# Layer-norm-1 output handed to the FFN as token-major bf16 in DRAM and transposed on load by DMA, replacing TensorE transposes

A Trainium2 kernel in raw Bass for eight cores, reviewed for correctness before it was run.

## The reference

~~~python
import jax, jax.numpy as jnp
from jax import lax
import numpy as np
D_MODEL = 2048
BATCH = 4
SEQ = 4096
DEPTH = 1
HEAD_DIM = 64
ATTN_WIDTH = D_MODEL // 2
CONV_WIDTH_CH = D_MODEL - ATTN_WIDTH
N_Q_HEADS = ATTN_WIDTH // HEAD_DIM
N_KV_HEADS = 4
GROUP = N_Q_HEADS // N_KV_HEADS
KV_WIDTH = N_KV_HEADS * HEAD_DIM
N_CONV_GROUPS = CONV_WIDTH_CH // HEAD_DIM
CONV_WIDTH = 3
WINDOW = 128
ROT_DIM = HEAD_DIM // 4
ROPE_THETA = 500000.0
D_FF = ((8 * D_MODEL // 3 + 255) // 256) * 256
IN_WIDTH = ATTN_WIDTH + 2 * KV_WIDTH + 3 * CONV_WIDTH_CH
SPLITS = [ATTN_WIDTH,
          ATTN_WIDTH + KV_WIDTH,
          ATTN_WIDTH + 2 * KV_WIDTH,
          ATTN_WIDTH + 2 * KV_WIDTH + CONV_WIDTH_CH,
          ATTN_WIDTH + 2 * KV_WIDTH + 2 * CONV_WIDTH_CH]
ATTN_SCALE = HEAD_DIM ** -0.5
DEEPNORM_ALPHA = (2 * DEPTH) ** 0.25
DEEPNORM_BETA = (8 * DEPTH) ** -0.25
LN_EPS = 1e-5
RMS_EPS = 1e-6
kernel_name = "hymba_conv_swa_sink_deepnorm_layer"
def _layer_norm(x, g, b):
    xf = x.astype(jnp.float32)
    mu = jnp.mean(xf, axis=-1, keepdims=True)
    var = jnp.mean(jnp.square(xf - mu), axis=-1, keepdims=True)
    y = (xf - mu) * lax.rsqrt(var + LN_EPS)
    return (y * g.astype(jnp.float32) + b.astype(jnp.float32)).astype(x.dtype)
def _rms_norm(x, g):
    xf = x.astype(jnp.float32)
    y = xf * lax.rsqrt(jnp.mean(jnp.square(xf), axis=-1, keepdims=True) + RMS_EPS)
    return (y * g.astype(jnp.float32)).astype(x.dtype)
def _partial_rope(t, positions):
    inv_freq = ROPE_THETA ** (-jnp.arange(0, ROT_DIM, 2, dtype=jnp.float32) / ROT_DIM)
    ang = positions.astype(jnp.float32)[..., None] * inv_freq
    cos = jnp.cos(ang)[:, :, None, :]
    sin = jnp.sin(ang)[:, :, None, :]
    tr = t[..., :ROT_DIM].astype(jnp.float32)
    t1, t2 = tr[..., :ROT_DIM // 2], tr[..., ROT_DIM // 2:]
    rot = jnp.concatenate([t1 * cos - t2 * sin, t2 * cos + t1 * sin], axis=-1).astype(t.dtype)
    return jnp.concatenate([rot, t[..., ROT_DIM:]], axis=-1)
def _sliding_window_attention(q, k, v, sinks):
    b, s = q.shape[0], q.shape[1]
    nb = s // WINDOW
    qb = q.reshape(b, nb, WINDOW, N_KV_HEADS, GROUP, HEAD_DIM)
    kb = k.reshape(b, nb, WINDOW, N_KV_HEADS, HEAD_DIM)
    vb = v.reshape(b, nb, WINDOW, N_KV_HEADS, HEAD_DIM)
    def with_prev(t):
        prev = jnp.concatenate([jnp.zeros_like(t[:, :1]), t[:, :-1]], axis=1)
        return jnp.concatenate([prev, t], axis=2)
    kk, vv = with_prev(kb), with_prev(vb)
    scores = jnp.einsum('bnqhgd,bnkhd->bnhgqk', qb, kk,
                        preferred_element_type=jnp.float32) * ATTN_SCALE
    qi = jnp.arange(WINDOW)[:, None]
    kj = jnp.arange(2 * WINDOW)[None, :]
    rel = qi + WINDOW - kj
    band = (rel >= 0) & (rel < WINDOW)
    first_block = (jnp.arange(nb) == 0)[:, None, None]
    valid = band[None] & ~(first_block & (kj < WINDOW)[None])
    scores = jnp.where(valid[None, :, None, None], scores, -jnp.inf)
    sink_col = jnp.broadcast_to(
        sinks.astype(jnp.float32).reshape(N_KV_HEADS, GROUP)[None, None, :, :, None, None],
        scores.shape[:-1] + (1,))
    probs = jax.nn.softmax(jnp.concatenate([scores, sink_col], axis=-1), axis=-1)[..., :-1]
    out = jnp.einsum('bnhgqk,bnkhd->bnqhgd', probs.astype(v.dtype), vv)
    return out.reshape(b, s, N_Q_HEADS * HEAD_DIM)
def _short_gated_conv(c_gate, b_gate, u, conv_w):
    z = c_gate * u
    s = z.shape[1]
    zp = jnp.pad(z, ((0, 0), (CONV_WIDTH - 1, 0), (0, 0)))
    y = conv_w[0] * zp[:, 0:s] + conv_w[1] * zp[:, 1:s + 1] + conv_w[2] * zp[:, 2:s + 2]
    return b_gate * y
def setup_inputs(seed: int = 0) -> dict:
    key = jax.random.key(seed)
    ks = jax.random.split(key, 16)
    f32 = jnp.float32
    x = jax.random.normal(ks[0], (BATCH, SEQ, D_MODEL), f32)
    offset = jax.random.randint(ks[1], (BATCH, 1), 0, 1024, dtype=jnp.int32)
    positions = (offset + jnp.arange(SEQ, dtype=jnp.int32)[None, :]).astype(jnp.int32)
    w_in = jax.random.normal(ks[2], (DEPTH, D_MODEL, IN_WIDTH), f32) * D_MODEL ** -0.5
    conv_w = jax.random.normal(ks[3], (DEPTH, CONV_WIDTH, CONV_WIDTH_CH), f32) * CONV_WIDTH ** -0.5
    sinks = jax.random.normal(ks[4], (DEPTH, N_Q_HEADS), f32) * 0.5
    g_attn = 1.0 + 0.02 * jax.random.normal(ks[5], (DEPTH, ATTN_WIDTH), f32)
    g_conv = 1.0 + 0.02 * jax.random.normal(ks[6], (DEPTH, CONV_WIDTH_CH), f32)
    w_out = jax.random.normal(ks[7], (DEPTH, D_MODEL, D_MODEL), f32) * (DEEPNORM_BETA * D_MODEL ** -0.5)
    ln1_g = 1.0 + 0.02 * jax.random.normal(ks[8], (DEPTH, D_MODEL), f32)
    ln1_b = 0.02 * jax.random.normal(ks[9], (DEPTH, D_MODEL), f32)
    w_gate = jax.random.normal(ks[10], (DEPTH, D_MODEL, D_FF), f32) * D_MODEL ** -0.5
    w_up = jax.random.normal(ks[11], (DEPTH, D_MODEL, D_FF), f32) * D_MODEL ** -0.5
    w_down = jax.random.normal(ks[12], (DEPTH, D_FF, D_MODEL), f32) * (DEEPNORM_BETA * D_FF ** -0.5)
    ln2_g = 1.0 + 0.02 * jax.random.normal(ks[13], (DEPTH, D_MODEL), f32)
    ln2_b = 0.02 * jax.random.normal(ks[14], (DEPTH, D_MODEL), f32)
    return {"x": x, "positions": positions, "w_in": w_in, "conv_w": conv_w,
            "sinks": sinks, "g_attn": g_attn, "g_conv": g_conv, "w_out": w_out,
            "ln1_g": ln1_g, "ln1_b": ln1_b, "w_gate": w_gate, "w_up": w_up,
            "w_down": w_down, "ln2_g": ln2_g, "ln2_b": ln2_b}
def reference(x, positions, w_in, conv_w, sinks, g_attn, g_conv, w_out,
              ln1_g, ln1_b, w_gate, w_up, w_down, ln2_g, ln2_b):
    b, s, _ = x.shape
    h = x
    for l in range(DEPTH):
        proj = h @ w_in[l]
        q, k, v, c_gate, b_gate, u = jnp.split(proj, SPLITS, axis=-1)
        q = _partial_rope(q.reshape(b, s, N_Q_HEADS, HEAD_DIM), positions)
        k = _partial_rope(k.reshape(b, s, N_KV_HEADS, HEAD_DIM), positions)
        v = v.reshape(b, s, N_KV_HEADS, HEAD_DIM)
        attn = _sliding_window_attention(q, k, v, sinks[l])
        conv = _short_gated_conv(c_gate, b_gate, u, conv_w[l])
        mixed = jnp.concatenate([_rms_norm(attn, g_attn[l]), _rms_norm(conv, g_conv[l])], axis=-1)
        mix_out = mixed @ w_out[l]
        h = _layer_norm(DEEPNORM_ALPHA * h + mix_out, ln1_g[l], ln1_b[l])
        ffn = (jax.nn.silu(h @ w_gate[l]) * (h @ w_up[l])) @ w_down[l]
        h = _layer_norm(DEEPNORM_ALPHA * h + ffn, ln2_g[l], ln2_b[l])
    return h
~~~

## The kernel before

This version passed the check below.

~~~python
import numpy as np
import ml_dtypes
import concourse.bass as bass
import concourse.mybir as mybir
from concourse.bass_utils import run_bass_kernel_spmd
F32 = mybir.dt.float32
BF16 = mybir.dt.bfloat16
I32 = mybir.dt.int32
U8 = mybir.dt.uint8
ALU = mybir.AluOpType
AF = mybir.ActivationFunctionType
AX = mybir.AxisListType
D = 2048
DFF = 5632
NTILE = 17
TOK = NTILE * 128
ALPHA = 2.0 ** 0.25
ATTN_SCALE = 0.125
LN_EPS = 1e-5
RMS_EPS = 1e-6
TWO_PI = 6.283185307179586
C1 = 6.28125
C2 = float(np.float32(TWO_PI - C1))
C3 = float(np.float32(TWO_PI - C1 - C2))
NWS = 3
GRAN = 256
def _dsize(dt):
    return {F32: 4, BF16: 2, I32: 4, U8: 1}[dt]
class Op:
    __slots__ = ("eng", "fn", "r", "w", "dma", "inc", "seq")
    def __init__(self, eng, fn, r, w, dma):
        self.eng, self.fn, self.r, self.w, self.dma = eng, fn, r, w, dma
        self.inc = False
        self.seq = 0
class Prog:
    def __init__(self, nc):
        self.nc = nc
        self.ops = []
        self.E = {"pe": nc.tensor, "act": nc.scalar, "dve": nc.vector, "pool": nc.gpsimd, "sp": nc.sync}
    def add(self, eng, fn, r=(), w=(), dma=None):
        rk, wk = {}, {}
        for x in r:
            for k in (x.res if isinstance(x, View) else (x,)):
                rk[k] = True
                if isinstance(k, tuple) and k[0] == "ps":
                    wk[k] = True
        for x in w:
            for k in (x.res if isinstance(x, View) else (x,)):
                wk[k] = True
        self.ops.append(Op(eng, fn, tuple(rk), tuple(wk), dma))
    def emit(self, final_wait_eng="sp"):
        nc, ops = self.nc, self.ops
        n = len(ops)
        last_w, rd_eng, rd_dma = {}, {}, {}
        need = [None] * n
        for i, op in enumerate(ops):
            d = {}
            for k in op.r:
                j = last_w.get(k)
                if j is not None:
                    d[j] = True
            for k in op.w:
                j = last_w.get(k)
                if j is not None:
                    d[j] = True
                for j in rd_eng.get(k, {}).values():
                    d[j] = True
                for j in rd_dma.get(k, ()):
                    d[j] = True
            d.pop(i, None)
            for k in op.r:
                if op.dma is not None:
                    rd_dma.setdefault(k, []).append(i)
                else:
                    rd_eng.setdefault(k, {})[op.eng] = i
            for k in op.w:
                last_w[k] = i
                rd_eng[k] = {}
                rd_dma[k] = []
            lst = []
            for j in d:
                pj = ops[j]
                if pj.dma is None and pj.eng == op.eng and op.eng == "pe":
                    continue
                lst.append(j)
                if pj.dma is None:
                    pj.inc = True
            need[i] = lst
        cnt = {}
        for op in ops:
            if op.dma is not None:
                key = ("dma", op.dma)
                cnt[key] = cnt.get(key, 0) + 16
                op.seq = cnt[key]
            elif op.inc:
                cnt[op.eng] = cnt.get(op.eng, 0) + 1
                op.seq = cnt[op.eng]
        for k, v in cnt.items():
            assert v < 32000, (k, v)
        sems = {}
        def sem_of(op):
            key = ("dma", op.dma) if op.dma is not None else op.eng
            if key not in sems:
                sems[key] = nc.alloc_semaphore(f"s{len(sems)}")
            return sems[key]
        waited = {e: {} for e in self.E}
        nwait = 0
        for i, op in enumerate(ops):
            e = self.E[op.eng]
            wl = {}
            for j in need[i]:
                pj = ops[j]
                s = sem_of(pj)
                if pj.seq > wl.get(s, 0):
                    wl[s] = pj.seq
            for s, v in wl.items():
                if waited[op.eng].get(s, 0) < v:
                    e.wait_ge(s, v)
                    waited[op.eng][s] = v
                    nwait += 1
            ins = op.fn(e)
            if op.dma is not None:
                ins.then_inc(sem_of(op), 16)
            elif op.inc:
                ins.then_inc(sem_of(op), 1)
        fe = self.E[final_wait_eng]
        for key, v in cnt.items():
            if isinstance(key, tuple) and key[0] == "dma":
                fe.wait_ge(sems[key], v)
        self.stats = dict(n_ops=n, n_wait=nwait, n_sems=len(sems))
class View:
    __slots__ = ("ap", "res")
    def __init__(self, ap, res):
        self.ap, self.res = ap, res
def build():
    nc = bass.Bass("TRN2", target_bir_lowering=False)
    pr = Prog(nc)
    def din(name, shape, dt):
        return nc.dram_tensor(name, list(shape), dt, kind="ExternalInput")
    x_c = din("x_c", [TOK, D], F32)
    xT_c = din("xT_c", [NTILE, 128, 2048], F32)
    pos_c = din("pos_c", [128, NTILE], I32)
    w_qkv = din("w_qkv", [3, 128, 8192], F32)
    w_cbu = din("w_cbu", [8, 128, 6144], F32)
    w_out = din("w_out", [4, 128, 8192], F32)
    w_gu = din("w_gu", [22, 128, 8192], F32)
    w_down = din("w_down", [4, 4, 128, 5632], F32)
    cf_d = din("cf", [128, 64], F32)
    gattn_d = din("gattn", [1, 1024], F32)
    ln1g_d = din("ln1g", [1, D], F32)
    ln1b_d = din("ln1b", [1, D], F32)
    ln2g_d = din("ln2g", [1, D], F32)
    ln2b_d = din("ln2b", [1, D], F32)
    ident_d = din("ident", [128, 128], BF16)
    mask_d = din("masks", [128, 512], BF16)
    out_c = nc.dram_tensor("out_c", [2048, D], F32, kind="ExternalOutput")
    h1_d = nc.dram_tensor("h1_scr", [2048, D], F32, kind="Internal")
    h1T_d = nc.dram_tensor("h1T_scr", [4, 128, 8192], BF16, kind="Internal")
    total = int(nc.sbuf_bytes_remaining) - 64
    slab = nc.alloc_sbuf_tensor("slab", [128, total], U8)
    base = int(nc.lookup_mloc(slab).addr)
    addr = {}
    class Region:
        def __init__(self, lo, hi):
            self.o, self.hi = lo, hi
        def sb(self, name, free, dt):
            al = GRAN if free * _dsize(dt) >= 1024 else 32
            self.o = (self.o + al - 1) // al * al
            h = nc.alloc_sbuf_tensor_at(name, [128, free], dt, offset=base + self.o)
            addr[id(h)] = (self.o, _dsize(dt))
            self.o += free * _dsize(dt)
            assert self.o <= self.hi, (name, self.o, self.hi)
            return h
    R = Region(0, total)
    ident = R.sb("ident", 128, BF16)
    small = R.sb("small", 224, F32)
    wsl = [R.sb(f"w{i}", 8192, BF16) for i in range(NWS)]
    body = R.o
    A = Region(body, total)
    KT = A.sb("KT", 2 * 640, BF16)
    Vt = A.sb("Vt", 5 * 260, BF16)
    xT = A.sb("xT", 4 * 2048, BF16)
    ktok = [A.sb(f"ktok{i}", 256, BF16) for i in range(4)]
    ropeA = [A.sb(f"ropeA{i}", 128, F32) for i in range(2)]
    ropeB = [A.sb(f"ropeB{i}", 128, F32) for i in range(2)]
    gattn = A.sb("gattn", 1024, F32)
    masks = A.sb("masks", 512, BF16)
    cosT = A.sb("cosT", NTILE * 8, F32)
    snT = A.sb("snT", NTILE * 16, F32)
    zh = A.sb("zh", 16, F32)
    xhz = A.sb("xhz", 32, BF16)
    expsink = A.sb("expsink", 16, F32)
    A.o = max(A.o, body + 4 * 8192)
    wsl.append(A.sb("w3", 8192, BF16))
    qtok = [A.sb(f"qtok{i}", 1024, BF16) for i in range(4)]
    qT = A.sb("qT", 8 * 512, BF16)
    mT = A.sb("mT", 16 * 512, BF16)
    ones = A.sb("ones", 128, BF16)
    cf = A.sb("cf", 64, F32)
    junk = A.sb("junk", 512, BF16)
    lngb = A.sb("lngb", 2 * 2048, F32)
    xpA = A.sb("xpA", 2048, F32)
    at_ = lambda t: Region(addr[id(t)][0], total)
    xpQ = at_(qtok[0]).sb("xpQ", 2048, F32)
    assert addr[id(qtok[3])][0] == addr[id(qtok[0])][0] + 3 * 2048
    xpT = at_(qT).sb("xpT", 2048, F32)
    h1Ts = [at_(xpA).sb("h1Ts0", 8 * 512, BF16), Region(addr[id(mT)][0] + 8192, total).sb("h1Ts1", 8 * 512, BF16)]
    s_lo = A.o
    rows = [A.sb(f"rows{i}", 2048, F32) for i in range(4)]
    b_lo = A.o
    h1b = [A.sb(f"h1b{i}", 2048, BF16) for i in range(2)]
    xpB = at_(h1b[0]).sb("xpB", 2048, F32)
    S = Region(s_lo, b_lo)
    atok = [S.sb(f"atok{i}", 1024, F32) for i in range(2)]
    pT = [S.sb(f"pT{i}", 1024, BF16) for i in range(4)]
    mtok = [S.sb(f"mtok{i}", 1024, BF16) for i in range(2)]
    ybuf = [S.sb(f"y{i}", 512, F32) for i in range(2)]
    sq = [S.sb(f"sq{i}", 512, BF16) for i in range(2)]
    rstd_c = S.sb("rstd_c", 512, F32)
    obuf = [S.sb(f"ob{i}", 512, F32) for i in range(2)]
    S = Region(b_lo, total)
    usb = S.sb("usb", 512, F32)
    zc = [S.sb(f"zc{i}", 514, F32) for i in range(2)]
    S.o = max(S.o, b_lo + 8192)
    obuf += [S.sb(f"ob{i}", 512, F32) for i in range(2, 8)]
    s_hi = S.o
    xTh = Region(s_hi - 4096, s_hi).sb("xTh", 2048, BF16)
    P0 = Region(s_lo, b_lo)
    posi = P0.sb("posi", NTILE, I32)
    posf = P0.sb("posf", NTILE, F32)
    NA = NTILE * 8
    alo, ang, kf, rr, rc, mm_ = [P0.sb(n, NA, F32) for n in ("alo", "ang", "kf", "rr", "rc", "mm_")]
    ki = P0.sb("ki", NA, I32)
    F = Region(body, total)
    h1T = F.sb("h1T", 2 * 8192, BF16)
    assert F.o <= addr[id(wsl[3])][0]
    sg = F.sb("sg", 512, F32)
    actT = F.sb("actT", 22 * 1024, BF16)
    lngb2 = F.sb("lngb2", 2 * 2048, F32)
    rows2 = [F.sb(f"rowsf{i}", 2048, F32) for i in range(8)]
    ps = nc.alloc_psum_tensor("ps", [128, 8 * 512], F32)
    psb = ps.bitcast(BF16)
    psid = {id(ps): 4, id(psb): 2}
    cache = {}
    def V(t, off, dims, p0=0, npart=128):
        dims = [list(x) for x in dims]
        key = (id(t), off, tuple(map(tuple, dims)))
        res = cache.get(key)
        if res is None:
            starts = [off]
            for st, c in dims[:-1]:
                starts = [s + st * i for s in starts for i in range(c)]
            st, c = dims[-1]
            lo_, hi_ = min(0, st * (c - 1)), max(0, st * (c - 1))
            out = {}
            if id(t) in psid:
                z = psid[id(t)]
                for s in starts:
                    for b in range((s + lo_) * z // 2048, (s + hi_) * z // 2048 + 1):
                        out[("ps", b)] = True
            elif t is small:
                for s in starts:
                    for e_ in range(s + lo_, s + hi_ + 1):
                        out[("sm", e_)] = True
            else:
                a0, z = addr[id(t)]
                for s in starts:
                    for g in range((a0 + (s + lo_) * z) // GRAN, (a0 + (s + hi_ + 1) * z - 1) // GRAN + 1):
                        out[g] = True
            res = cache[key] = tuple(out)
        Fr = t.shape[1]
        return View(bass.AP(t, p0 * Fr + off, [[Fr, npart]] + dims), res)
    def DAP(t, off, dims):
        return bass.AP(t, off, [list(x) for x in dims])
    def PS(b, off=0, n=512):
        return V(ps, b * 512 + off, [[1, n]])
    def sm(o, n=1):
        return V(small, o, [[1, n]])
    def mm(out, lhsT, rhs, start, stop):
        pr.add("pe", lambda e: e.matmul(out.ap, lhsT=lhsT.ap, rhs=rhs.ap, start=start, stop=stop), r=[lhsT, rhs], w=[out])
    def transpose(out, in_):
        idv = V(ident, 0, [[1, 128]])
        pr.add("pe", lambda e: e.transpose(out=out.ap, in_=in_.ap, identity=idv.ap), r=[in_, idv], w=[out])
    def act(out, in_, func, scale=1.0, bias=None, accum=None):
        kw = {}
        r, w = [in_], [out]
        if isinstance(scale, View):
            r.append(scale)
            kw["scale"] = scale.ap
        elif scale != 1.0:
            kw["scale"] = scale
        if bias is not None:
            r.append(bias)
            kw["bias"] = bias.ap
        if accum is not None:
            w.append(accum)
            kw["accum_out"] = accum.ap
        pr.add("act", lambda e: e.activation(out=out.ap, in_=in_.ap, func=func, **kw), r=r, w=w)
    def acopy(out, in_):
        pr.add("act", lambda e: e.copy(out=out.ap, in_=in_.ap), r=[in_], w=[out])
    def tt(out, in0, in1, op):
        pr.add("dve", lambda e: e.tensor_tensor(out=out.ap, in0=in0.ap, in1=in1.ap, op=op), r=[in0, in1], w=[out])
    def ts(out, in0, s1, s2, op0, op1=None):
        r = [in0] + [s for s in (s1, s2) if isinstance(s, View)]
        g = lambda s: s.ap if isinstance(s, View) else s
        if op1 is None:
            pr.add("dve", lambda e: e.tensor_scalar(out=out.ap, in0=in0.ap, scalar1=g(s1), scalar2=None, op0=op0), r=r, w=[out])
        else:
            pr.add("dve", lambda e: e.tensor_scalar(out=out.ap, in0=in0.ap, scalar1=g(s1), scalar2=g(s2), op0=op0, op1=op1), r=r, w=[out])
    def stt(out, in0, s, in1, op0, op1, accum=None):
        r = [in0, in1] + ([s] if isinstance(s, View) else [])
        w = [out] + ([accum] if accum is not None else [])
        sv = s.ap if isinstance(s, View) else s
        kw = {"accum_out": accum.ap} if accum is not None else {}
        pr.add("dve", lambda e: e.scalar_tensor_tensor(out=out.ap, in0=in0.ap, scalar=sv, in1=in1.ap, op0=op0, op1=op1, **kw), r=r, w=w)
    def dcopy(out, in_):
        pr.add("dve", lambda e: e.tensor_copy(out=out.ap, in_=in_.ap), r=[in_], w=[out])
    def memset(out, val):
        pr.add("dve", lambda e: e.memset(out.ap, val), w=[out])
    def load(eng, out, src, key, r=()):
        pr.add(eng, lambda e: e.dma_start(out=out.ap, in_=src), r=r, w=[out], dma=key)
    def store(dst, in_, key, w=()):
        pr.add("sp", lambda e: e.dma_start(out=dst, in_=in_.ap), r=[in_], w=w, dma=key)
    sm_next = [0]
    def smalloc(n=1):
        o = sm_next[0]
        sm_next[0] += n
        assert sm_next[0] <= 224
        return o
    ab_seq = [(w_, i) for p in range(4) for w_, n in (("qkv", 3), ("cbu", 8), ("out", 4)) for i in ((2, 0, 1) if w_ == "qkv" and p > 0 else range(n))]
    ab_n = [0, 0]
    def ab_load():
        i = ab_n[0]
        ab_n[0] += 1
        if i >= len(ab_seq):
            return
        w_, k = ab_seq[i]
        src = {"qkv": w_qkv, "cbu": w_cbu, "out": w_out}[w_][k, :, :]
        n = 6144 if w_ == "cbu" else 8192
        s = i % 4
        parts = 4 if i < 3 else (1 if w_ == "cbu" else 2)
        for h in range(parts):
            m = n // parts
            if i == 0:
                xload(h + 1)
            load("pool", V(wsl[s], h * m, [[1, m]]), src[:, h * m:(h + 1) * m], ("w", s, h))
        if i == 2:
            xload(0)
    def ab_take():
        i = ab_n[1]
        ab_n[1] += 1
        return i % 4
    ws_i = [0]
    def wload(src, n, behind=()):
        s = ws_i[0] % NWS
        ws_i[0] += 1
        load("pool", V(wsl[s], 0, [[1, n]]), src, ("w", s, 0), r=behind)
        return s
    def xload(tile):
        if tile == 0:
            load("pool", V(xTh, 0, [[1, 2048]]), xT_c[0, :, :], ("xTh",))
        else:
            i = (tile - 1) % 4
            load("pool", V(xT, i * 2048, [[1, 2048]]), xT_c[tile, :, :], ("xT", i))
    full = lambda t, n: V(t, 0, [[1, n]])
    load("sp", full(posi, NTILE), pos_c.ap(), ("c", "posi"))
    load("sp", full(cf, 64), cf_d.ap(), ("c", "cf"))
    load("sp", full(ident, 128), ident_d.ap(), ("c", "ident"))
    load("sp", full(masks, 512), mask_d.ap(), ("c", "masks"))
    for _ in range(4):
        ab_load()
    memset(full(ones, 128), 1.0)
    memset(V(Vt, 64, [[65, 20]]), 1.0)
    EPS_RMS, EPS_LN = sm(smalloc()), sm(smalloc())
    memset(EPS_RMS, RMS_EPS)
    memset(EPS_LN, LN_EPS)
    a1 = lambda t: full(t, NA)
    dcopy(full(posf, NTILE), full(posi, NTILE))
    bcp = V(posf, 0, [[1, NTILE], [0, 8]])
    tt(V(ang, 0, [[8, NTILE], [1, 8]]), bcp, V(cf, 0, [[0, NTILE], [1, 8]]), ALU.mult)
    tt(V(alo, 0, [[8, NTILE], [1, 8]]), bcp, V(cf, 8, [[0, NTILE], [1, 8]]), ALU.mult)
    ts(a1(kf), a1(ang), 1.0 / TWO_PI, None, ALU.mult)
    dcopy(a1(ki), a1(kf))
    dcopy(a1(kf), a1(ki))
    stt(a1(rr), a1(kf), -C1, a1(ang), ALU.mult, ALU.add)
    stt(a1(rr), a1(kf), -C2, a1(rr), ALU.mult, ALU.add)
    stt(a1(rr), a1(kf), -C3, a1(rr), ALU.mult, ALU.add)
    tt(a1(rr), a1(rr), a1(alo), ALU.add)
    def wrap(t):
        ts(a1(mm_), a1(t), float(np.pi), -TWO_PI, ALU.is_gt, ALU.mult)
        tt(a1(t), a1(t), a1(mm_), ALU.add)
        ts(a1(mm_), a1(t), -float(np.pi), TWO_PI, ALU.is_lt, ALU.mult)
        tt(a1(t), a1(t), a1(mm_), ALU.add)
        ts(a1(t), a1(t), 3.1415925, -3.1415925, ALU.min, ALU.max)
    wrap(rr)
    ts(a1(rc), a1(rr), float(np.pi / 2), None, ALU.add)
    wrap(rc)
    sin_hi = V(snT, 8, [[16, NTILE], [1, 8]])
    act(sin_hi, V(rr, 0, [[8, NTILE], [1, 8]]), AF.Sin)
    act(a1(cosT), a1(rc), AF.Sin)
    pr.add("act", lambda e: e.mul(out=V(snT, 0, [[16, NTILE], [1, 8]]).ap, in_=sin_hi.ap, mul=-1.0), r=[sin_hi], w=[V(snT, 0, [[16, NTILE], [1, 8]])])
    act(full(expsink, 16), V(cf, 48, [[1, 16]]), AF.Exp)
    def ln_stats(o):
        def s1():
            pr.add("dve", lambda e: e.tensor_reduce(out=V(small, o + 8, [[1, 2]]).ap, in_=V(small, o, [[4, 2], [1, 4]]).ap, op=ALU.add, axis=AX.X), r=[sm(o, 8)], w=[sm(o + 8, 2)])
            ts(sm(o + 10), sm(o + 8), -1.0 / D, None, ALU.mult)
            tt(sm(o + 11), sm(o + 10), sm(o + 10), ALU.mult)
            stt(sm(o + 11), sm(o + 9), 1.0 / D, sm(o + 11), ALU.mult, ALU.subtract)
            act(sm(o + 12), sm(o + 11), AF.Ln, bias=EPS_LN)
            act(sm(o + 13), sm(o + 12), AF.Exp, scale=-0.5)
        return s1
    def ln_apply(row, o, gb, half=None):
        lo, n = (0, 2048) if half is None else (half * 1024, 1024)
        def s2():
            rv = V(row, lo, [[1, n]])
            stt(rv, rv, sm(o + 10), V(gb, lo, [[1, n]]), ALU.add, ALU.mult)
            stt(rv, rv, sm(o + 13), V(gb, 2048 + lo, [[1, n]]), ALU.mult, ALU.add)
        return s2
    ln1_o = [smalloc(14) for _ in range(4)]
    att_o = smalloc(2 * 8 + 4 * 3)
    def ln1_tail(p, t, banks):
        hb = h1b[t % 2]
        def cast():
            store(h1_d[(4 * p + t) * 128:(4 * p + t + 1) * 128, :], full(rows[t], 2048), ("h1", t), w=[("dh1", 4 * p + t)])
            acopy(full(hb, 2048), full(rows[t], 2048))
        def tr():
            b0, b1 = (nb8(), nb8()) if p == 3 else banks
            for c in range(16):
                b = b0 if c < 8 else b1
                transpose(V(psb, b * 1024 + (c % 8) * 128, [[1, 128]]), V(hb, c * 128, [[1, 128]]))
            acopy(V(h1Ts[0], t * 128, [[512, 8], [1, 128]]), V(psb, b0 * 1024, [[128, 8], [1, 128]]))
            dcopy(V(h1Ts[1], t * 128, [[512, 8], [1, 128]]), V(psb, b1 * 1024, [[128, 8], [1, 128]]))
            if t == 3:
                for h in range(2):
                    store(h1T_d[p, :, h * 4096:(h + 1) * 4096], full(h1Ts[h], 4096), ("h1Ts", h), w=[("dh1T", p, h)])
        return cast, tr
    bank = [0]
    def nb8():
        b = bank[0] % 8
        bank[0] += 1
        return b
    def h1T_load(b_):
        for th in range(2):
            load("sp", V(h1T, th * 8192, [[1, 8192]]), h1T_d[2 * b_ + th, :, :], ("h1T", th), r=[("dh1T", 2 * b_ + th, 0), ("dh1T", 2 * b_ + th, 1)])
    bg = {}
    def run_bg(point):
        for f in bg.pop(point, ()):
            f()
    wq = {}
    for p in range(4):
        tiles = ([0] if p == 0 else []) + [1 + 4 * p + i for i in range(4)]
        rot = [4, 5, 6, 7] if p > 0 else [0, 1, 2, 3, 4, 5, 6, 7]
        ri = [0]
        def nb():
            b = rot[ri[0] % len(rot)]
            ri[0] += 1
            return b
        def xcol(tile, c):
            if tile == 0:
                return V(xTh, c * 128, [[1, 128]])
            return V(xT, ((tile - 1) % 4) * 2048 + c * 128, [[1, 128]])
        def rope(b, tile, nh, dst, dst_dims, i):
            if nh == 8:
                hd = [[64, 8]]
                bc = lambda t_, o_, inner: V(t_, o_, [[0, 8]] + inner)
                tmp = lambda t_: V(t_, 0, [[16, 8], [1, 16]])
                tmp3 = lambda t_: V(t_, 0, [[16, 8], [8, 2], [1, 8]])
            else:
                hd = [[64, 4]]
                bc = lambda t_, o_, inner: V(t_, o_, [[0, 4]] + inner)
                tmp = lambda t_: V(t_, 0, [[16, 4], [1, 16]])
                tmp3 = lambda t_: V(t_, 0, [[16, 4], [8, 2], [1, 8]])
            tt(tmp3(ropeA[i]), V(ps, b * 512, hd + [[8, 2], [1, 8]]), bc(cosT, tile * 8, [[0, 2], [1, 8]]), ALU.mult)
            tt(tmp3(ropeB[i]), V(ps, b * 512 + 8, hd + [[-8, 2], [1, 8]]), bc(snT, tile * 16, [[8, 2], [1, 8]]), ALU.mult)
            tt(V(dst[0], dst[1], dst_dims), tmp(ropeA[i]) if nh == 8 else V(ropeA[i], 0, [[32, 2], [16, 2], [1, 16]]),
               tmp(ropeB[i]) if nh == 8 else V(ropeB[i], 0, [[32, 2], [16, 2], [1, 16]]), ALU.add)
        def qkv_mm(cg, tile, b, quarters):
            for qu in quarters:
                for c in range(4 * qu, 4 * qu + 4):
                    mm(PS(b), xcol(tile, c), V(wsl[wq[cg]], c * 512, [[1, 512]]), c == 0, c == 15)
        def qkv_group(cg, tile, b=None):
            if b is None:
                b = nb()
                qkv_mm(cg, tile, b, range(4))
            i = (tile + cg) % 2
            tl = (tile - 1) % 4
            if cg < 2:
                q = qtok[tl]
                acopy(V(q, cg * 64 + 16, [[128, 8], [1, 48]]), V(ps, b * 512 + 16, [[64, 8], [1, 48]]))
                rope(b, tile, 8, (q, cg * 64), [[128, 8], [1, 16]], i)
            else:
                kt = ktok[tl]
                acopy(V(kt, 16, [[64, 2], [128, 2], [1, 48]]), V(ps, b * 512 + 16, [[128, 2], [64, 2], [1, 48]]))
                acopy(V(Vt, tile % 5 * 260, [[65, 4], [1, 64]]), V(ps, b * 512 + 256, [[64, 4], [1, 64]]))
                rope(b, tile, 4, (kt, 0), [[64, 2], [128, 2], [1, 16]], i)
        def k_tr(tile, b=None):
            tl = (tile - 1) % 4
            b = nb() if b is None else b
            for c in range(2):
                transpose(V(psb, b * 1024 + c * 128, [[1, 128]]), V(ktok[tl], c * 128, [[1, 128]]))
            dcopy(V(KT, tile % 5 * 128, [[640, 2], [1, 128]]), V(psb, b * 1024, [[128, 2], [1, 128]]))
        def q_tr(tile, b=None):
            tl = (tile - 1) % 4
            b = nb() if b is None else b
            for j in range(8):
                transpose(V(psb, b * 1024 + j * 128, [[1, 128]]), V(qtok[tl], j * 128, [[1, 128]]))
            acopy(V(qT, tl * 128, [[512, 8], [1, 128]]), V(psb, b * 1024, [[128, 8], [1, 128]]))
        def att_scores(a):
            t, c = a // 2, a % 2
            gp = 4 * p + t
            mko = 256 if (p == 0 and t == 0) else 0
            for ci, tile in ((0, gp), (1, gp + 1)):
                for kk in range(2):
                    mm(PS(2 * kk + ci), V(KT, c * 640 + tile % 5 * 128, [[1, 128]], p0=64 * kk, npart=64),
                       V(qT, 4 * c * 512 + t * 128, [[512, 4], [1, 128]], p0=64 * kk, npart=64), True, True)
            for kk in range(2):
                buf = pT[(2 * a + kk) % 4]
                act(full(buf, 1024), V(ps, 2 * kk * 512, [[1, 1024]]), AF.Exp, scale=ATTN_SCALE)
                pr_v = V(buf, 0, [[512, 2], [128, 4], [1, 128]])
                tt(pr_v, pr_v, V(masks, mko, [[128, 2], [0, 4], [1, 128]]), ALU.mult)
        def att_pv(a):
            t, c = a // 2, a % 2
            gp = 4 * p + t
            for kk in range(2):
                kv = c + 2 * kk
                buf = pT[(2 * a + kk) % 4]
                for g in range(4):
                    for ci, tile in ((0, gp), (1, gp + 1)):
                        mm(PS(2 * kk, g * 65, 65), V(buf, ci * 512 + g * 128, [[1, 128]]), V(Vt, tile % 5 * 260 + kv * 65, [[1, 65]]), ci == 0, ci == 1)
            at = atok[t % 2]
            so = att_o + 16 + (t % 4) * 3
            for kk in range(2):
                kv = c + 2 * kk
                do = att_o + 8 * kk
                tt(sm(do, 4), V(ps, 2 * kk * 512 + 64, [[65, 4]]), V(expsink, 4 * kv, [[1, 4]]), ALU.add)
                pr.add("dve", lambda e, do=do: e.reciprocal(out=sm(do + 4, 4).ap, in_=sm(do, 4).ap), r=[sm(do, 4)], w=[sm(do + 4, 4)])
                tt(V(at, kv * 256, [[64, 4], [1, 64]]), V(ps, 2 * kk * 512, [[65, 4], [1, 64]]), V(small, do + 4, [[1, 4], [0, 64]]), ALU.mult)
            sqv = V(at, c * 256, [[512, 2], [1, 256]])
            act(V(junk, 0, [[256, 2], [1, 256]]), sqv, AF.Square, accum=sm(so + c))
        def att_norm(t):
            so = att_o + 16 + (t % 4) * 3
            tt(sm(so + 2), sm(so), sm(so + 1), ALU.add)
            act(sm(so + 2), sm(so + 2), AF.Ln, scale=1.0 / 1024.0, bias=EPS_RMS)
            act(sm(so + 2), sm(so + 2), AF.Exp, scale=-0.5)
            stt(full(mtok[t % 2], 1024), full(atok[t % 2], 1024), sm(so + 2), full(gattn, 1024), ALU.mult, ALU.mult)
        def att_mt(t):
            for j in range(8):
                transpose(V(psb, 3 * 1024 + j * 128, [[1, 128]]), V(mtok[t % 2], j * 128, [[1, 128]]))
            acopy(V(mT, t * 128, [[512, 8], [1, 128]]), V(psb, 3 * 1024, [[128, 8], [1, 128]]))
        def conv_mm(s, g, b, cs=range(16)):
            for c in cs:
                mm(PS(b), V(wsl[s], c * 384 + g * 128, [[1, 128]]), V(xT, c * 128, [[2048, 4], [1, 128]]), c == 0, c == 15)
        def conv_halo(s):
            for g, off in ((0, 0), (2, 2)):
                for c in range(16):
                    mm(PS(1, off, 2), V(wsl[s], c * 384 + g * 128, [[1, 128]]), V(xhz, c * 2, [[1, 2]]), c == 0, c == 15)
        qn = [0]
        def q_step(cg, tile):
            qkv_group(cg, tile)
            run_bg(qn[0])
            qn[0] += 1
        own = tiles[-4:]
        if p == 0:
            for cg in range(3):
                wq[cg] = ab_take()
                bk = [4 * (cg % 2) + i for i in range(4)]
                for n_ in range(4):
                    for i, tile in enumerate(own):
                        if cg > 0:
                            qkv_mm(cg, tile, bk[i], [n_])
                        elif i <= n_:
                            qkv_mm(cg, tile, bk[i], range(n_ + 1) if i == n_ else [n_])
                        if n_ == 3:
                            qkv_group(cg, tile, bk[i])
                if cg < 2:
                    ab_load()
            q_tr(own[0], 4)
            dcopy(V(xhz, 0, [[2, 16], [1, 2]]), V(xTh, 126, [[128, 16], [1, 2]]))
            for i in range(4):
                k_tr(own[i], (5, 6, 7, 5)[i])
            qkv_mm(2, 0, 4, range(4))
            qkv_group(2, 0, 4)
            q_tr(own[1], 6)
            k_tr(0, 7)
            att_scores(0)
        else:
            wq[2] = ab_take()
            for i, tile in enumerate(tiles):
                q_step(2, tile)
                if i >= 2:
                    k_tr(tiles[i - 2])
            ab_load()
            wq[0] = ab_take()
            q_step(0, own[0])
            k_tr(own[2])
            q_step(0, own[1])
            k_tr(own[3])
            for tile in own[2:]:
                q_step(0, tile)
            ab_load()
            wq[1] = ab_take()
            q_step(1, own[0])
            q_step(1, own[1])
            q_tr(own[0])
            q_step(1, own[2])
            q_tr(own[1])
            att_scores(0)
            q_step(1, own[3])
        ab_load()
        att_pv(0)
        q_tr(own[2], 6)
        if p == 0:
            behind = [V(wsl[0], 6144, [[1, 2048]])]
            load("sp", full(gattn, 1024), DAP(gattn_d, 0, [[0, 128], [1, 1024]]), ("c", "gattn"), r=behind)
        def xpl(dt):
            dst, key = ((xpA, 0), (xpQ, 1), (xpT, 2), (xpB, 3))[dt]
            r0 = (1 + 4 * p) * 128
            load("sp", V(dst, 0, [[512, 4], [1, 512]]), DAP(x_c, r0 * D + dt * 512, [[D, 128], [128 * D, 4], [1, 512]]), ("xp", key))
        BS = 7
        for u in range(8):
            s = ab_take()
            zs = u % 2
            a = u + 1
            if 0 < u < 7:
                att_scores(a)
            if u == 0:
                conv_mm(s, 0, 4, range(8))
                att_scores(a)
                conv_mm(s, 0, 4, range(8, 16))
            else:
                conv_mm(s, 0, 4)
            if u == 0:
                q_tr_late = own[3]
                b_save = rot
                tl = (q_tr_late - 1) % 4
                for j in range(8):
                    transpose(V(psb, 7 * 1024 + j * 128, [[1, 128]]), V(qtok[tl], j * 128, [[1, 128]]))
                acopy(V(qT, tl * 128, [[512, 8], [1, 128]]), V(psb, 7 * 1024, [[128, 8], [1, 128]]))
            conv_mm(s, 2, 5)
            if p == 0:
                conv_halo(s)
            acopy(full(usb, 512), PS(5))
            if p == 0:
                o_uh = att_o
                uh = V(rstd_c, 2 * u, [[1, 2]])
                acopy(uh, PS(1, 2, 2))
                tt(V(zc[zs], 0, [[1, 2]]), PS(1, 0, 2), uh, ALU.mult)
            else:
                dcopy(V(zc[zs], 0, [[1, 2]]), V(zh, 2 * u, [[1, 2]]))
            if u == 1:
                xpl(1)
                xpl(0)
            elif u == 3 and p == 0:
                load("sp", V(lngb, 0, [[1, 2048]]), DAP(ln1g_d, 0, [[0, 128], [1, D]]), ("lng", 0))
                load("sp", V(lngb, 2048, [[1, 2048]]), DAP(ln1b_d, 0, [[0, 128], [1, D]]), ("lng", 1))
            elif u == 7:
                xpl(2)
            if 0 < u < 7:
                att_pv(a)
            if u in (1, 3, 5, 7):
                att_mt(u // 2)
            if u >= 1:
                mm(PS(BS), full(ones, 128), full(sq[(u - 1) % 2], 512), u == 1, False)
            tt(V(zc[zs], 2, [[1, 512]]), PS(4), full(usb, 512), ALU.mult)
            act(full(ybuf[zs], 512), V(zc[zs], 2, [[1, 512]]), AF.Copy, scale=V(cf, 16 + 3 * u + 2, [[1, 1]]))
            dcopy(V(zh, 2 * u, [[1, 2]]), V(zc[zs], 512, [[1, 2]]))
            stt(full(ybuf[zs], 512), V(zc[zs], 1, [[1, 512]]), V(cf, 16 + 3 * u + 1, [[1, 1]]), full(ybuf[zs], 512), ALU.mult, ALU.add)
            stt(full(ybuf[zs], 512), V(zc[zs], 0, [[1, 512]]), V(cf, 16 + 3 * u, [[1, 1]]), full(ybuf[zs], 512), ALU.mult, ALU.add)
            if 1 < a < 8 and a % 2 == 1:
                att_norm(a // 2)
            if u == 0:
                conv_mm(s, 1, 6, range(8))
                att_pv(a)
                conv_mm(s, 1, 6, range(8, 16))
                att_norm(0)
            else:
                conv_mm(s, 1, 6)
            ab_load()
            ob = full(obuf[u], 512)
            tt(ob, PS(6), full(ybuf[zs], 512), ALU.mult)
            act(full(sq[zs], 512), ob, AF.Square)
        if p < 3:
            for i in range(4):
                xload(1 + 4 * (p + 1) + i)
        xpl(3)
        if p == 3:
            h1T_load(0)
        wo = [ab_take() for _ in range(4)]
        def og(dt, t, b, lo):
            for c in range(8 * lo, 8 * lo + 8):
                mm(PS(b), V(mT, c * 512 + t * 128, [[1, 128]]), V(wsl[wo[dt]], c * 512, [[1, 512]]), c == 0, c == 15)
        order = [(dt, t) for dt in range(4) for t in range(4)]
        lead = {}
        for k in range(5):
            lead[k] = k
            og(order[k][0], order[k][1], k, 0)
            if k == 0:
                mm(PS(BS), full(ones, 128), full(sq[1], 512), False, True)
        act(full(rstd_c, 512), PS(BS), AF.Ln, scale=1.0 / 1024.0, bias=EPS_RMS)
        act(full(rstd_c, 512), full(rstd_c, 512), AF.Exp, scale=-0.5)
        for j in range(8):
            stt(V(mT, (8 + j) * 512, [[1, 512]]), full(obuf[j], 512), V(cf, 40 + j, [[1, 1]]), full(rstd_c, 512), ALU.mult, ALU.mult)
        def o_evac(k, b):
            dt, t = order[k]
            o = ln1_o[t]
            rv = V(rows[t], dt * 512, [[1, 512]])
            stt(rv, V((xpA, xpQ, xpT, xpB)[dt], t * 512, [[1, 512]]), ALPHA, PS(b), ALU.mult, ALU.add, accum=sm(o + dt))
            act(full(junk, 512), rv, AF.Square, accum=sm(o + 4 + dt))
        bseq = [5, 6, 7, 0, 1, 2, 3, 4]
        for k, (dt, t) in enumerate(order):
            if k < 5:
                b = k
            else:
                b = bseq[(k - 5) % 8]
                og(dt, t, b, 0)
            og(dt, t, b, 1)
            if t == 3:
                ab_load()
            o_evac(k, b)
            if k >= 13:
                ln_stats(ln1_o[k - 13])()
        ln_stats(ln1_o[3])()
        bg = {}
        for t in range(4):
            cast, tr = ln1_tail(p, t, ((0, 1), (2, 3))[t % 2])
            bg.setdefault(2 * t, []).append(ln_apply(rows[t], ln1_o[t], lngb, 0))
            bg.setdefault(2 * t + 1, []).append(ln_apply(rows[t], ln1_o[t], lngb, 1))
            bg.setdefault(2 * t + 2, []).append(cast)
            bg.setdefault(2 * t + 4, []).append(tr)
    ln2_o = [smalloc(14) for _ in range(8)]
    load_seq = []
    gu_behind = {1: [V(h1T, 0, [[1, 8192]])], 2: [V(h1T, 8192, [[1, 8192]])]}
    for b_ in range(2):
        for hf in range(2):
            load_seq += [("gu", hf * 11 + i) for i in range(11)]
            load_seq += [("dn", hf * 2 + pc, dt) for dt in range(3 if b_ + hf == 2 else 4) for pc in range(2)]
    lpos = [0]
    slot_of = {}
    def ensure(n):
        while lpos[0] < min(n, len(load_seq)):
            k = load_seq[lpos[0]]
            if k[0] == "gu":
                slot_of[lpos[0]] = wload(w_gu[k[1], :, :], 8192, gu_behind.get(lpos[0], ()))
            else:
                slot_of[lpos[0]] = wload(w_down[k[1], k[2], :, :], 5632)
            lpos[0] += 1
    use = [0]
    def take():
        i = use[0]
        use[0] += 1
        ensure(i + NWS)
        return slot_of[i]
    todo = []
    gn = [0]
    def ln2_half(t, h):
        ln_apply(rows2[t], ln2_o[t], lngb2, h)()
        store(out_c[(8 + t) * 128:(9 + t) * 128, h * 1024:(h + 1) * 1024], V(rows2[t], h * 1024, [[1, 1024]]), ("outh", t, h))
    def ln2_full(b_, t):
        def f1():
            ln_stats(ln2_o[t])()
            ln_apply(rows2[t], ln2_o[t], lngb2)()
            r0 = (8 * b_ + t) * 128
            store(out_c[r0:r0 + 128, :], full(rows2[t], 2048), ("out", t))
        return f1
    def rows_load(b_, t):
        r0 = (8 * b_ + t) * 128
        load("sp", full(rows2[t], 2048), h1_d[r0:r0 + 128, :], ("rows2", t), r=[("dh1", 8 * b_ + t)])
    for b_ in range(2):
        for hf in range(2):
            for fp in range(11):
                s = take()
                for i in range(2):
                    f = 2 * fp + i
                    for th in range(2):
                        bg_, bu_ = nb8(), nb8()
                        for gi, bb in ((0, bg_), (1, bu_)):
                            for c in range(16):
                                mm(PS(bb), V(wsl[s], c * 512 + gi * 256 + i * 128, [[1, 128]]), V(h1T, th * 8192 + c * 512, [[1, 512]]), c == 0, c == 15)
                        act(full(sg, 512), PS(bg_), AF.Silu)
                        tt(V(actT, f * 1024 + th * 512, [[1, 512]]), PS(bu_), full(sg, 512), ALU.mult)
                        if b_ == 0 and hf == 0:
                            run_bg(gn[0])
                        gn[0] += 1
                    if b_ == 0 and hf == 0 and f == 6:
                        load("sp", V(lngb2, 0, [[1, 2048]]), DAP(ln2g_d, 0, [[0, 128], [1, D]]), ("lng2", 0))
                        load("sp", V(lngb2, 2048, [[1, 2048]]), DAP(ln2b_d, 0, [[0, 128], [1, D]]), ("lng2", 1))
                        for t in range(8):
                            rows_load(0, t)
                    if b_ == 1 and hf == 0 and f >= 1 and todo:
                        t = todo.pop(0)
                        ln2_full(0, t)()
                        if t >= 2:
                            rows_load(1, t - 2)
                        if t == 7:
                            rows_load(1, 6)
                            rows_load(1, 7)
            if hf == 1 and b_ == 0:
                h1T_load(1)
            final = b_ == 1 and hf == 1
            def dn(b, w, w0, pc, t):
                for k in range(11):
                    mm(PS(b), V(actT, (pc * 11 + k) * 1024 + t * 128, [[1, 128]]), V(w, w0 + k * 512, [[1, 512]]), pc == 0 and k == 0, pc == 1 and k == 10)
            def d_evac(b, dt, t):
                rv = V(rows2[t], dt * 512, [[1, 512]])
                if hf == 0:
                    stt(rv, rv, ALPHA, PS(b), ALU.mult, ALU.add)
                else:
                    stt(rv, rv, 1.0, PS(b), ALU.mult, ALU.add, accum=sm(ln2_o[t] + dt))
                    act(full(sg, 512), rv, AF.Square, accum=sm(ln2_o[t] + 4 + dt))
            for dt in range(2 if final else 4):
                bks = [nb8() for _ in range(8)]
                for pc in range(2):
                    s = take()
                    for t in range(8):
                        dn(bks[t], wsl[s], 0, pc, t)
                        if pc == 1:
                            d_evac(bks[t], dt, t)
                if final and dt == 0:
                    for pc in range(2):
                        load("pool", V(h1T, pc * 8192, [[1, 5632]]), w_down[2 + pc, 3, :, :], ("wl", pc))
            if final:
                s0, s1 = take(), take()
                for t in range(8):
                    for dt, ws_ in ((2, ((wsl[s0], 0), (wsl[s1], 0))), (3, ((h1T, 0), (h1T, 8192)))):
                        b = nb8()
                        for pc in range(2):
                            dn(b, ws_[pc][0], ws_[pc][1], pc, t)
                        d_evac(b, dt, t)
                    ln_stats(ln2_o[t])()
                    ln2_half(t, 0)
                    ln2_half(t, 1)
            if hf == 1 and b_ == 0:
                todo = list(range(8))
    pr.emit()
    return nc, pr
def _host_consts():
    bf = ml_dtypes.bfloat16
    ident = np.eye(128, dtype=np.float32).astype(bf)
    k = np.arange(128)[:, None]
    q = np.arange(128)[None, :]
    maskp = (k > q).astype(np.float32).astype(bf)
    maskc = (k <= q).astype(np.float32).astype(bf)
    inv64 = 500000.0 ** (-np.arange(0, 16, 2, dtype=np.float64) / 16.0)
    hi = inv64.astype(np.float32)
    lo = (inv64 - hi.astype(np.float64)).astype(np.float32)
    invf = np.broadcast_to(np.concatenate([hi, lo])[None, :], (128, 16)).copy()
    return ident, maskp, maskc, invf
_CACHE = {}
def make_in_maps(x, positions, w_in, conv_w, sinks, g_attn, g_conv, w_out, ln1_g, ln1_b, w_gate, w_up, w_down, ln2_g, ln2_b, cores=range(8)):
    ident, maskp, maskc, invf = _host_consts()
    f = lambda a: np.ascontiguousarray(np.asarray(a, dtype=np.float32))
    x = np.asarray(x)
    positions = np.asarray(positions)
    wi = np.asarray(w_in[0], np.float32)
    qkv = f(wi[:, :1536].reshape(16, 128, 3, 512).transpose(2, 1, 0, 3)).reshape(3, 128, 8192)
    cbu = f(wi[:, 1536:].reshape(16, 128, 3, 8, 128).transpose(3, 1, 0, 2, 4)).reshape(8, 128, 6144)
    wo = f(np.asarray(w_out[0]).reshape(16, 128, 4, 512).transpose(2, 1, 0, 3)).reshape(4, 128, 8192)
    gu = np.stack([np.asarray(w_gate[0]).reshape(16, 128, 22, 256), np.asarray(w_up[0]).reshape(16, 128, 22, 256)], axis=0)
    gu = f(gu.transpose(3, 2, 1, 0, 4)).reshape(22, 128, 8192)
    wd = f(np.asarray(w_down[0]).reshape(4, 11, 128, 4, 512).transpose(0, 3, 2, 1, 4)).reshape(4, 4, 128, 5632)
    shared = {
        "w_qkv": qkv, "w_cbu": cbu, "w_out": wo, "w_gu": gu, "w_down": wd,
        "cf": f(np.concatenate([invf, np.asarray(conv_w[0], np.float32).reshape(3, 8, 128).transpose(2, 1, 0).reshape(128, 24),
                                np.asarray(g_conv[0], np.float32).reshape(8, 128).T,
                                np.broadcast_to(np.asarray(sinks[0], np.float32)[None, :], (128, 16))], axis=1)),
        "gattn": f(g_attn[0]).reshape(1, 1024),
        "ln1g": f(ln1_g[0]).reshape(1, D), "ln1b": f(ln1_b[0]).reshape(1, D), "ln2g": f(ln2_g[0]).reshape(1, D), "ln2b": f(ln2_b[0]).reshape(1, D),
        "ident": ident,
    }
    maps = []
    for core in cores:
        b, half = core // 2, core % 2
        s0 = half * 2048
        xc = np.zeros((TOK, D), np.float32)
        pc = np.zeros((TOK,), np.int32)
        xc[128:] = x[b, s0:s0 + 2048]
        pc[128:] = positions[b, s0:s0 + 2048]
        if half == 1:
            xc[:128] = x[b, s0 - 128:s0]
            pc[:128] = positions[b, s0 - 128:s0]
        m = dict(shared)
        m["x_c"] = xc
        m["xT_c"] = np.ascontiguousarray(xc.reshape(NTILE, 128, 16, 128).transpose(0, 3, 2, 1)).reshape(NTILE, 128, 2048)
        m["pos_c"] = np.ascontiguousarray(pc.reshape(NTILE, 128).T)
        m["masks"] = np.concatenate([maskp, maskc, maskp if half == 1 else np.zeros_like(maskp), maskc], axis=1)
        maps.append(m)
    return maps
def kernel(**inputs):
    if "nc" not in _CACHE:
        _CACHE["nc"] = build()[0]
    nc = _CACHE["nc"]
    maps = make_in_maps(**inputs)
    res = run_bass_kernel_spmd(nc, maps, core_ids=list(range(8)))
    out = np.empty((4, 4096, D), np.float32)
    for core in range(8):
        b, half = core // 2, core % 2
        out[b, half * 2048:(half + 1) * 2048] = np.asarray(res.results[core]["out_c"])
    return out
~~~

## The change

The FFN needs the normalised hidden state feature-major in bf16. Instead of transposing each 128-token tile on TensorE, evacuating PSUM into two staging buffers and storing the transposed block, the kernel now stores the bf16 tile token-major to a DRAM scratch `h1b_d`. `h1T_load` then fills `h1T` with sixteen crossbar DMA transposes of 512 tokens by 128 features per 512-token group. This takes 64 blocks of sixteen 128×128 sub-transposes' worth of work, and their PSUM copies, off TensorE, ScalarE and VectorE.

~~~diff
--- before.py
+++ after.py
@@ -154,9 +154,9 @@
     ident_d = din("ident", [128, 128], BF16)
     mask_d = din("masks", [128, 512], BF16)
     out_c = nc.dram_tensor("out_c", [2048, D], F32, kind="ExternalOutput")
     h1_d = nc.dram_tensor("h1_scr", [2048, D], F32, kind="Internal")
-    h1T_d = nc.dram_tensor("h1T_scr", [4, 128, 8192], BF16, kind="Internal")
+    h1b_d = nc.dram_tensor("h1b_scr", [2048, D], BF16, kind="Internal")
     total = int(nc.sbuf_bytes_remaining) - 64
     slab = nc.alloc_sbuf_tensor("slab", [128, total], U8)
     base = int(nc.lookup_mloc(slab).addr)
     addr = {}
@@ -203,9 +203,8 @@
     at_ = lambda t: Region(addr[id(t)][0], total)
     xpQ = at_(qtok[0]).sb("xpQ", 2048, F32)
     assert addr[id(qtok[3])][0] == addr[id(qtok[0])][0] + 3 * 2048
     xpT = at_(qT).sb("xpT", 2048, F32)
-    h1Ts = [at_(xpA).sb("h1Ts0", 8 * 512, BF16), Region(addr[id(mT)][0] + 8192, total).sb("h1Ts1", 8 * 512, BF16)]
     s_lo = A.o
     rows = [A.sb(f"rows{i}", 2048, F32) for i in range(4)]
     b_lo = A.o
     h1b = [A.sb(f"h1b{i}", 2048, BF16) for i in range(2)]
@@ -417,32 +416,28 @@
             stt(rv, rv, sm(o + 13), V(gb, 2048 + lo, [[1, n]]), ALU.mult, ALU.add)
         return s2
     ln1_o = [smalloc(14) for _ in range(4)]
     att_o = smalloc(2 * 8 + 4 * 3)
-    def ln1_tail(p, t, banks):
+    def ln1_tail(p, t):
         hb = h1b[t % 2]
+        r0 = (4 * p + t) * 128
         def cast():
-            store(h1_d[(4 * p + t) * 128:(4 * p + t + 1) * 128, :], full(rows[t], 2048), ("h1", t), w=[("dh1", 4 * p + t)])
+            store(h1_d[r0:r0 + 128, :], full(rows[t], 2048), ("h1", t), w=[("dh1", 4 * p + t)])
             acopy(full(hb, 2048), full(rows[t], 2048))
-        def tr():
-            b0, b1 = (nb8(), nb8()) if p == 3 else banks
-            for c in range(16):
-                b = b0 if c < 8 else b1
-                transpose(V(psb, b * 1024 + (c % 8) * 128, [[1, 128]]), V(hb, c * 128, [[1, 128]]))
-            acopy(V(h1Ts[0], t * 128, [[512, 8], [1, 128]]), V(psb, b0 * 1024, [[128, 8], [1, 128]]))
-            dcopy(V(h1Ts[1], t * 128, [[512, 8], [1, 128]]), V(psb, b1 * 1024, [[128, 8], [1, 128]]))
-            if t == 3:
-                for h in range(2):
-                    store(h1T_d[p, :, h * 4096:(h + 1) * 4096], full(h1Ts[h], 4096), ("h1Ts", h), w=[("dh1T", p, h)])
-        return cast, tr
+            store(h1b_d[r0:r0 + 128, :], full(hb, 2048), ("h1b", t % 2), w=[("dh1b", 4 * p + t)])
+        return cast
     bank = [0]
     def nb8():
         b = bank[0] % 8
         bank[0] += 1
         return b
     def h1T_load(b_):
         for th in range(2):
-            load("sp", V(h1T, th * 8192, [[1, 8192]]), h1T_d[2 * b_ + th, :, :], ("h1T", th), r=[("dh1T", 2 * b_ + th, 0), ("dh1T", 2 * b_ + th, 1)])
+            k = 2 * b_ + th
+            for c in range(16):
+                out = V(h1T, th * 8192 + c * 512, [[1, 512]])
+                src = DAP(h1b_d, k * 512 * D + c * 128, [[D, 512], [1, 128]])
+                pr.add("sp", lambda e, out=out, src=src: e.dma_start_transpose(out=out.ap, in_=src), r=[("dh1b", 4 * k + i) for i in range(4)], w=[out], dma=("h1T", th, c))
     bg = {}
     def run_bg(point):
         for f in bg.pop(point, ()):
             f()
@@ -721,13 +716,12 @@
                 ln_stats(ln1_o[k - 13])()
         ln_stats(ln1_o[3])()
         bg = {}
         for t in range(4):
-            cast, tr = ln1_tail(p, t, ((0, 1), (2, 3))[t % 2])
+            cast = ln1_tail(p, t)
             bg.setdefault(2 * t, []).append(ln_apply(rows[t], ln1_o[t], lngb, 0))
             bg.setdefault(2 * t + 1, []).append(ln_apply(rows[t], ln1_o[t], lngb, 1))
             bg.setdefault(2 * t + 2, []).append(cast)
-            bg.setdefault(2 * t + 4, []).append(tr)
     ln2_o = [smalloc(14) for _ in range(8)]
     load_seq = []
     gu_behind = {1: [V(h1T, 0, [[1, 8192]])], 2: [V(h1T, 8192, [[1, 8192]])]}
     for b_ in range(2):
~~~

## The check

The check is the build for the chip, then a run in the instruction-level simulator with its race detector on. The run must end, and the outputs must be finite and agree with the reference within bounds. The ways it can end:

A. it passes
B. a data race: two accesses to the same memory (SBUF, PSUM or DRAM) that nothing orders, a PSUM bank conflict among them
C. a semaphore race: a wait that different increments can meet, or an increment or clear that is not ordered with a wait and can change what the wait sees
D. deadlock or hang: instructions wait on each other for ever, whether the build finds the cycle, the simulator stops, or the run times out
E. NaN or inf turns up in an output or on the way
F. wrong values: finite, but they differ from the reference by more than the check allows
G. a read of memory that was never written or still holds another tile's data, or an access out of bounds
H. the build refuses the kernel: no space, an operand or instruction that the hardware rules do not allow, or a check of the builder such as low-precision accumulation
I. the chip stops the program with an error

## The review, before the run

**Transposing DMA, legality (least trusted).** The call is `e.dma_start_transpose(out=out.ap, in_=src)` on SP. The source is `[[D, 512], [1, 128]]` and the destination is `[128, 512]` in SBUF. Both are bf16, with 512 rows (a multiple of 16) and 128 columns. The Trainium skill, "DMA: Bandwidth & Descriptors", asks for an SP or ACT issuer, a 2-byte dtype, an SBUF destination, a row multiple of 16 and 32-byte alignment. Within the slab, `body` is 1280 + 3·16384 = 50432, a multiple of 256, and chunks step by 1024 bytes, so alignment holds if the slab base is aligned. The builder's own rules for this method are not visible, so a refusal remains possible.

**Two transposing streams.** All transposes go out on SP. Pool issues only casting loads and ACT issues no DMA, so the cross-stream corruption case cannot arise.

**Layout.** The old block put feature `c*128+p` of token `t*128+i` at `[p, c*512 + t*128 + i]`. The new source offset `k*512*D + c*128`, transposed into `th*8192 + c*512`, gives the same place. `k = 2*b_ + th` matches `p`, and bf16 rounding is still the one `acopy`.

**RAW through `h1b_d`.** The store writes `("dh1b", 4*p + t)`. The transpose reads `("dh1b", 4*k + i)` for i = 0..3, so the four tiles of its group are covered. In program order, tiles 0–7 are stored during p = 1 and 2, before `h1T_load(0)` late in p = 3. Tiles 8–11 are stored in p = 3 and tiles 12–15 at FFN points 2, 4, 6, 8. All of these precede `h1T_load(1)`, which comes after the gate/up loop of `b_ == 0, hf == 1`. Every row and column is written before it is read.

**Semaphore `("h1b", t % 2)`.** It gets two stores per pass, eight in all, so 128. Tile t+2's `acopy` overwrites the same `h1b` buffer and therefore waits for tile t's store through `rd_dma`; its own store follows that `acopy`. Between passes, `usb`, `zc` and `xpB` overwrite the buffers and carry the same dependency. Two increments on one key are never in flight together. Waits at 32 and 64 for groups 0 and 1 are therefore exact even when later stores have already finished.

**Semaphores `("h1T", th, c)`.** There are 32 keys with two transposes each. The second waits for PE's reads of the first, and PE had waited on it. The total is 3 engine semaphores plus 104 DMA keys = 107, up from 77, against 256 in hardware. A smaller builder pool would refuse it, but no shown line states one.

**`h1T` destination reuse.** It overlaps `KT`, `Vt`, `xT`, `ktok`, the rope buffers, `gattn`, `masks` and the small tables. All uses in p = 3 precede `h1T_load(0)`; the 256-byte granules supply WAR waits. Each 1024-byte chunk owns exactly four granules. `gu_behind` covers both halves, so Pool waits for all 16 transposes of each.

**`h1b` lifetime.** Its DMA reader replaces a PE reader. In the FFN, `rows2[5]` and `rows2[6]` overlap `h1b`. Their loads are issued after f = 6, when 14 background points have run and the last cast was point 8. Their writes wait for the stores.

**Deadlock.** SP runs in order. The transposes depend only on earlier operations, and the Pool loads waiting on them come later in the program. No cycle appears.

**PSUM.** Removing `tr` frees banks 0–3 in the q steps. In the FFN it drops eight `nb8()` calls, so later rotation is unchanged.

**Removed names.** `h1Ts` and `h1T_d` have no remaining uses. `ln1_tail(p, t)` returns one function and its caller takes one. The lambda binds `out` and `src` as defaults, so late binding is avoided.

**Numerics.** Operand values equal the old ones; transposing is a bit copy.

Chances: A 0.74, B 0.04, C 0.03, D 0.02, E 0.01, F 0.04, G 0.02, H 0.09, I 0.01.

Forecast: A.

## The result

The version passed the check. It also gave the right result on a Trainium2 chip.

## An earlier try

An earlier version of this change failed with a semaphore race:

~~~text
SemaphoreRace: PE (I-8436) waits for semaphore $139 s39 >= 16, which can be met by SP (I-7946) (incremented it to 16) and also by SP (I-7971) (incremented it to 256): on hardware the wait may pass after either.
~~~

From that version to this one:

~~~diff
--- before.py
+++ after.py
@@ -436,7 +436,7 @@
             for c in range(16):
                 out = V(h1T, th * 8192 + c * 512, [[1, 512]])
                 src = DAP(h1b_d, k * 512 * D + c * 128, [[D, 512], [1, 128]])
-                pr.add("sp", lambda e, out=out, src=src: e.dma_start_transpose(out=out.ap, in_=src), r=[("dh1b", 4 * k + i) for i in range(4)], w=[out], dma=("h1T", th))
+                pr.add("sp", lambda e, out=out, src=src: e.dma_start_transpose(out=out.ap, in_=src), r=[("dh1b", 4 * k + i) for i in range(4)], w=[out], dma=("h1T", th, c))
     bg = {}
     def run_bg(point):
         for f in bg.pop(point, ()):
~~~

## Which parts matter

Each of these was run through the same check:

- the change without its part at lines 207 to 207 (from `h1Ts = [at_(xpA).sb("h1Ts0", 8 * 512, BF16), Region(addr[id(mT)][0] + `) of the kernel before: passed the check

## Why

**Completion counts on `h1T`.** This is the place the runs decide. `h1T_load` issues sixteen transposes per half back to back on SP, and PE reads the half chunk by chunk.

The earlier try gave all sixteen one key, `dma=("h1T", th)`. Their increments then ran 16, 32, up to 16·16 = 256, with nothing ordering one transpose's completion before the next. The tool reported a PE wait for `s39 >= 16` that SP's increment to 16 or its increment to 256 could meet. A count of 16 did not say which chunk had landed.

The Trainium skill, "DMA: Bandwidth & Descriptors", describes the hardware side: engines post their increments separately, so two transfers in flight on one semaphore can fill a wait early. It asks for one semaphore per in-flight slot.

The passing version differs only in `dma=("h1T", th, c)`. Each of the 32 keys gets one increment of 16 per `h1T_load`, two in all. The second transpose of a chunk overwrites bytes that PE read in block 0, so it waits for those reads. PE had already waited for the first fill before reading, so the two increments cannot be confused.

**`h1b_d` in DRAM.** The store declares `w=[("dh1b", 4 * p + t)]`, and the transpose reads `[("dh1b", 4 * k + i) for i in range(4)]`, which names the four tiles of its 512 tokens. The casts of passes 0 to 2 run in the next pass's q steps. Tiles 0–7 are therefore stored before `h1T_load(0)` in p = 3. Tiles 12–15 are stored at FFN points 2, 4, 6 and 8, well before `h1T_load(1)`. Dropping either declaration would remove the declared edge between store and transpose; not run.

**The `("h1b", t % 2)` key.** It is shared by eight stores, yet no two are in flight together. The next `acopy` into the same `h1b` buffer waits for the earlier store, and the next store on that key waits for that `acopy`. One key for both buffers would lose this property, since stores of neighbouring tiles may overlap; not run.

**Destination reuse.** `h1T` lies over `KT`, `Vt`, `xT` and tables such as `gattn` and `masks`. In code order their last uses in p = 3 come first and `h1T_load(0)` follows. The granule tracking in `V` turns the overlap into waits. The SP queue thus waits only for earlier work, so no cycle forms. `gu_behind` makes the second and third Pool weight loads of the FFN wait, each for all sixteen chunks of one half as filled by `h1T_load(0)`.

**Layout and values.** The source offset `k * 512 * D + c * 128` with `[[D, 512], [1, 128]]`, once transposed, puts feature `c*128 + p` on partition p at column `th * 8192 + c * 512 + token`. The old path filled the same place through `h1Ts`. The only rounding is still the `acopy` to bf16.

**The removed `h1Ts` line.** With that allocation left in, the check also passed. It only named addresses already in use and no operation touched it, so its removal is tidying.

**Not settled.** The runs do not show which of the other dependencies could be dropped, nor whether one key per half with every reader waiting for 256 would also pass. Neither was run. No timing is shown.

## On a chip

A simulator pass leaves open how real crossbar transposes behave when several are in flight; the skill page on DMA warns of silent corruption between two transposing streams, and in the code every DMA transpose is issued from SP. This version gave the right result on a Trainium2 chip. How often it was run there is not shown.

## The review in hindsight

The forecast was right. The deciding step was the count "There are 32 keys with two transposes each", followed by the remark that the second transpose waits for PE's reads of the first. The earlier try confirms that this was the load-bearing place, since with sixteen transposes on one key the check failed.

The review still ranked legality first and gave the semaphore keys a short paragraph. It did not say what one key per half would have done.

Two details are wrong. The paragraph under The change speaks of "64 blocks of sixteen 128×128 sub-transposes"; the old code did 4 passes × 4 tiles × 16 = 256 transposes in all. The review also speaks of waits at 32 and 64 for the `h1b` keys generally. For `("h1b", 1)` SP has already waited for 96 when `xpl(3)` of p = 3 overwrites the tail of `h1b[1]`, so the transposes of groups 0 and 1 emit no further wait on that key. Neither point touches the verdict.

## What to carry to other kernels

When one DMA is split into several issued back to back, give each piece that a consumer waits for separately its own semaphore; the earlier try shared one over sixteen and was refused as a race. Where transfers share a semaphore and a consumer waits for one of them separately, check that each one is issued only after the previous one is known to be complete. When data goes through DRAM, check that the load waits for the completion of every store it reads, because sharing a queue does not order them.
